# A change to a kernel

A Trainium2 kernel in raw Bass. Each change is traced through the code before it is run; then its result is given, and at the end why.

## The inputs

From the reference program:

~~~python
D_MODEL = 1024
BATCH = 1
SEQ = 512
DEPTH = 1
DEC_BATCH = 8
DEC_SEQ = 16
PAST_LEN = 1024
CHUNK = 64
CONV_W = 4
LRU_WIDTH = 1024
LRU_HEADS = 8
LRU_BLOCK = LRU_WIDTH // LRU_HEADS
LRU_C = 8.0
D_INNER = 2 * D_MODEL
SSD_HEAD_DIM = 64
SSD_HEADS = D_INNER // SSD_HEAD_DIM
SSD_GROUPS = 4
HEADS_PER_GROUP = SSD_HEADS // SSD_GROUPS
D_STATE = 128
SSD_CONV_DIM = D_INNER + 2 * SSD_GROUPS * D_STATE
N_BRANCH = 2
FFN_DIM = 2816
EPS = 1e-6
IN_COLS = 2 * LRU_WIDTH + D_INNER + SSD_CONV_DIM + SSD_HEADS + N_BRANCH * D_MODEL
kernel_name = 'hybrid_rglru_ssd_macaron_stream_step'
~~~

The reference program's inputs, by name, type and shape:

~~~text
x_prompt: float32 [1, 512, 1024]
x_sample: float32 [8, 16, 1024]
state_lru_conv: float32 [1, 8, 3, 1024]
state_lru_h: float32 [1, 8, 1024]
state_ssd_conv: float32 [1, 8, 3, 3072]
state_ssd_h: float32 [1, 8, 32, 64, 128]
norm_ffn1_g: float32 [1, 1024]
ffn1_w_up: float32 [1, 1024, 5632]
ffn1_w_down: float32 [1, 2816, 1024]
norm_mix_g: float32 [1, 1024]
w_in: float32 [1, 1024, 9248]
b_gate: float32 [1, 2048]
lru_conv_w: float32 [1, 4, 1024]
lru_conv_b: float32 [1, 1024]
lru_w_rg: float32 [1, 8, 128, 128]
lru_b_rg: float32 [1, 1024]
lru_w_ig: float32 [1, 8, 128, 128]
lru_b_ig: float32 [1, 1024]
lru_lambda: float32 [1, 1024]
ssd_conv_w: float32 [1, 4, 3072]
ssd_conv_b: float32 [1, 3072]
ssd_dt_bias: float32 [1, 32]
ssd_A_log: float32 [1, 32]
ssd_D: float32 [1, 32]
ssd_norm_g: float32 [1, 2048]
w_br_lru: float32 [1, 1024, 1024]
w_br_ssd: float32 [1, 2048, 1024]
w_out: float32 [1, 1024, 1024]
norm_ffn2_g: float32 [1, 1024]
ffn2_w_up: float32 [1, 1024, 5632]
ffn2_w_down: float32 [1, 2816, 1024]
norm_final_g: float32 [1024]
~~~

## The kernel

This version passes the check below. Parts that the changes do not touch are left out, as marked.

~~~python
from contextlib import ExitStack
import concourse.bass as bass
from concourse import mybir
F32 = mybir.dt.float32
F32R = mybir.dt.float32r
ACT = mybir.ActivationFunctionType
ALU = mybir.AluOpType
P = 128
D_MODEL = 1024
SEQ, DEC_B, DEC_L = 512, 8, 16
TOK = SEQ + DEC_B * DEC_L
HALF = TOK // 2
KT = D_MODEL // P
NT = TOK // P
FFN = 2816
FFN_GROUPS = [8, 8, 6]
HEADS, HD, NS = 32, 64, 128
GROUPS, HPG = 4, 8
PAIRS = HPG // 2
D_INNER = 2048
CONV_TILES = KT + 24
COL_GATE, COL_Z, COL_XBC, COL_DT, COL_MIX = 1024, 2048, 4096, 7168, 7200
HIST = 3
EXT_P = HIST + SEQ
EXT = EXT_P + DEC_B * (HIST + DEC_L)
TAIL = HIST * (1 + DEC_B)
EPS = 1e-6
TINY = 1e-30
GELU_C, GELU_A = 0.7978845608028654, 0.044715
UP_UNITS = [2 * n for n in FFN_GROUPS]
FFN_UNITS = sum(UP_UNITS) + 8 * len(FFN_GROUPS)
PRE_OUTS = 2 + 2 * NT
U_FFN1, O_FFN1 = 0, PRE_OUTS
U_LRU, O_LRU = U_FFN1 + FFN_UNITS, O_FFN1 + FFN_UNITS
U_DT, O_DT = U_LRU + 2 * KT, O_LRU + 2 * KT
GRP_UNITS, GRP_OUTS = 18, 30
UG_Z, UG_MIX, UG_BR = 6, 10, 14
OG_Z = 6
OG_MIX = (10, 15, 20, 21)
OG_OLD, OG_NEW = (11, 16), (13, 18)
OG_BR = 22
U_GRP, O_GRP = U_DT + 1, O_DT + 1
U_MRG, O_MRG = U_GRP + GROUPS * GRP_UNITS, O_GRP + GROUPS * GRP_OUTS
U_OUT, O_OUT = U_MRG + KT, O_MRG + KT
O_TAIL = O_OUT + KT
TAIL_OUTS = 5
U_FFN2, O_FFN2 = U_OUT + KT, O_TAIL + TAIL_OUTS
U_END, O_FIN = U_FFN2 + FFN_UNITS, O_FFN2 + FFN_UNITS
V_SCW, V_SCB, V_LCB = 0, 96, 120
V_LCW, V_BR, V_BI, V_LAM, V_NF1, V_NMIX, V_NF2, V_SNG, V_BG = (128 + x for x in (0, 32, 40, 48, 56, 64, 72, 80, 96))
V_SET1 = 112
def norm_index(kind):
    return {"ffn1": 0, "mix": 1, "grp": 2, "ffn2": 2 + GROUPS}[kind]
SQ_FFN1, SQ_MIX, SQ_GRP, SQ_FFN2 = 0, KT, 2 * KT, 2 * KT + GROUPS * PAIRS
LV_P, LV_Q, LV_LA, LV_IX, LV_V, LV_U0, LV_AH, LV_U1, LV_A0, LV_SCAN, LV_Y = range(1, 12)
LV = 11
LA_G2, LA_TR, LA_TI, LA_TG, LA_A, LA_T2, LA_A2, LA_SQ = range(1, 9)
LA = 8
SA_BT, SA_L, SA_ES = 1, 2, 3
SA = 3
SV_CBM, SV_XD, SV_XDD, SV_G, SV_T1, SV_T2, SV_Y, SV_H0, SV_H1 = range(1, 10)
SV, SV_GRP = 9, 4 * 9 + 7
SP_XT, SP_CB, SP_SEG, SP_YD, SP_E, SP_YO, SP_ST = range(1, 8)
SP, SP_GRP = 7, 4 * 7 + 6
DT_V, DT_A = 16, 8
N_PARAMS, N_CONST = 17, 18
SEMAPHORES = """const xin0 xin1 xin2 xin3 xin4 params w_in0 w_in1 w_hi_done w_lo_done out_ready out_free
sq_done sq_summed rs_act rs_step xn_done xh_done xl_done ff_th ff_hi ff_lo start_v start_a
hist_in ext_in conv tail_in wg_in gates_mm lru_v lru_a htail_in spill e_out eg_in
dt_v dt_a dt_p gtr xb_th xb_out z_th z_out eq_mm eq_cp m_built ht_zero ssd_p ssd_a ssd_v bseq
h0_in hs_step hs_out hp_mm hp_cp hp_out yz acc_zero gate_th gate_out gate_in0 gate_in1 mg_b mg_v yl_hi_done yl_lo_done
mh_done ml_done reload tails_out gfin fin_a fin_v y_dma""".split()
def feature_tile(buf, i):
    return buf[:, bass.ds(i, 1), :].rearrange("p o n -> p (o n)")
def halves(ap):
    return ap.rearrange("p (h c) -> p h c", h=2)
def sampled(ap):
    return ap.rearrange("p (b c) -> p b c", b=DEC_B)
def layer(nc, x_prompt, x_sample, state_lru_conv, state_lru_h, state_ssd_conv, state_ssd_h,
# ... lines 80 to 86 left out
    with ctx:
        def sb(stack, name, shape, dt=F32):
            return stack.enter_context(nc.sbuf_tensor(name, shape, dt))
        s = {n: ctx.enter_context(nc.semaphore(n)) for n in SEMAPHORES}
        resid = sb(ctx, "resid", [P, KT, TOK])
        act_hi = sb(ctx, "act_hi", [P, KT, TOK], F32R)
        act_lo = sb(ctx, "act_lo", [P, KT, TOK], F32R)
# ... lines 94 to 97 left out
        ones = sb(ctx, "ones", [P, P])
# ... lines 99 to 111 left out
        squares = sb(ctx, "squares", [P, 2, TOK])
        rstd = sb(ctx, "rstd", [P, TOK])
        rtmp = sb(ctx, "rtmp", [P, TOK])
        rvar = sb(ctx, "rvar", [P, TOK])
# ... lines 116 to 127 left out
            tail_rows = sb(sc, "tail_rows", [TAIL, CONV_TILES * P])
            htail_rows = sb(sc, "htail_rows", [1 + DEC_B, D_MODEL])
# ... lines 130 to 133 left out
        mix = ExitStack()
# ... lines 135 to 161 left out
        eq = sb(mix, "eq", [P, PAIRS * (DEC_B + 1)])
        xf = sb(mix, "xf", [P, PAIRS + 2, TOK])
# ... lines 164 to 178 left out
        y_t = squares[:, 0, 0:512].rearrange("p (q l) -> p q l", q=PAIRS)
# ... lines 180 to 183 left out
        pu = [ctx.enter_context(nc.psum_tensor(f"pu{i}", [P, 2, 512], F32)) for i in range(2)]
        pn = [ctx.enter_context(nc.psum_tensor(f"pn{i}", [P, 2, 512], F32)) for i in range(2)]
        x_spill = nc.dram_tensor("x_spill", [P, KT * TOK], F32, kind="Internal").ap()
        e_spill = nc.dram_tensor("e_spill", [HEADS, TOK], F32, kind="Internal").ap()
        gate_spill = nc.dram_tensor("gate_spill", [KT, P, 2 * TOK], F32, kind="Internal").ap()
        gate_buf = (rtmp[:, :], ext[:, HIST:HIST + TOK], ext[:, HIST:HIST + TOK], rtmp[:, :])
        def v(col, n=1):
            return vec[:, bass.ds(col, n)]
        def out(o):
            return pu[o % 2][:, :, 0:HALF]
        FFNS = ((U_FFN1, O_FFN1, 0, ffn1_w_up[0], ffn1_w_down[0]),
                (U_FFN2, O_FFN2, 22, ffn2_w_up[0], ffn2_w_down[0]))
        W_IN = w_in[0]
# ... lines 197 to 199 left out
        def ffn_plan(u, o, ci):
            for gi, n in enumerate(FFN_GROUPS):
                yield gi, n, u, o, ci, u + 2 * n, o + 2 * n
                u, o, ci = u + 2 * n + KT, o + 2 * n + KT, ci + n
# ... lines 204 to 206 left out
            def load(k, base, per, i, src, nk=KT, wide=False):
                side = (base + k) % 2
                if not (isinstance(i, int) and base + per * i + k < 2):
                    sp.wait_ge(s["w_lo_done"], per * i + (base + k - 1))
                dst = w_raw[:, side, 0:nk, :]
                if wide:
                    dst = w_raw[:, side, :, :].rearrange("p (k two) c -> p k (two c)", two=2)
                sp.dma_start(dst, src).then_inc(s[f"w_in{side}"], 16)
            def cols(w, c, k0=0, nk=KT, width=P):
                return w[k0 * P:(k0 + nk) * P, bass.ds(c, width)].rearrange("(k p) c -> p k c", p=P)
# ... lines 217 to 272 left out
        def _(pool):
            steps = [0]
            def chain(ins):
                steps[0] += 1
                ins.then_inc(s["const"], 1)
                pool.wait_ge(s["const"], steps[0])
# ... lines 279 to 306 left out
            def history(n, c):
                pool.wait_ge(s["conv"], n * 7 + 1)
                dst = ext[:, EXT_P:EXT].rearrange("p (b c) -> p b c", b=DEC_B)[:, :, 0:HIST]
                src = hist[:, bass.ds(c, 1), :].rearrange("p o (b w) -> p (o b) w", b=DEC_B)
                pool.tensor_copy(dst, src).then_inc(s["hist_in"], 1)
            def last_rows(n, c):
                pool.wait_ge(s["ext_in"], n * 3 + 3)
                dst = tail[:, bass.ds(c, 1), :].rearrange("p o w -> p (o w)")
                pool.tensor_copy(dst[:, 0:HIST], ext[:, SEQ:EXT_P]).then_inc(s["tail_in"], 1)
                src = ext[:, EXT_P:EXT].rearrange("p (b c) -> p b c", b=DEC_B)[:, :, DEC_L:DEC_L + HIST]
                pool.tensor_copy(dst[:, HIST:TAIL].rearrange("p (b w) -> p b w", b=DEC_B), src).then_inc(s["tail_in"], 1)
                pool.wait_ge(s["tail_in"], n * 2 + 2)
# ... lines 319 to 338 left out
                def load_state(qq):
                    for a in range(2):
                        pool.dma_start(h0[:, a, :, :], h_src[bass.ds(g * PAIRS + (2 * qq + a), 1)].rearrange(
                            "o r b n -> r (o b) n")).then_inc(s["h0_in"], 16)
# ... lines 343 to 364 left out
                pool.wait_ge(s["hs_out"], g * 64 + 64)
                pool.wait_ge(s["hp_out"], g * 16 + 16)
                pool.wait_ge(s["gate_out"], g * 64 + 48)
            pool.wait_ge(s["out_free"], O_OUT)
            pool.dma_start(x_res[:, :, :].rearrange("p k t -> p (k t)"), x_spill).then_inc(s["reload"], 16)
            pool.wait_ge(s["out_free"], O_TAIL + TAIL_OUTS)
            pool.dma_start(lru_conv_p[0, 0], tail_rows[0:HIST, 0:D_MODEL]).then_inc(s["tails_out"], 16)
            pool.dma_start(ssd_conv_p[0, 0], tail_rows[0:HIST, D_MODEL:]).then_inc(s["tails_out"], 16)
            pool.dma_start(lru_conv_s[0].rearrange("b w c -> (b w) c"), tail_rows[HIST:TAIL, 0:D_MODEL]).then_inc(s["tails_out"], 16)
            pool.dma_start(ssd_conv_s[0].rearrange("b w c -> (b w) c"), tail_rows[HIST:TAIL, D_MODEL:]).then_inc(s["tails_out"], 16)
# ... lines 375 to 380 left out
        def _(pe):
            def open_out(o):
                if not (isinstance(o, int) and o < 2):
                    pe.wait_ge(s["out_free"], o - 1)
            def products(dst, side, tiles, hi, lo, ready=None):
                n, at, ins = 3 * len(tiles), 0, None
                for k, c in tiles:
                    if ready:
                        ready(k)
                    for w, a in ((w_hi, hi), (w_hi, lo), (w_lo, hi)):
                        for h in range(2):
                            ins = pe.matmul(dst[:, h, :], w[:, side, c, :], a[:, k, h * HALF:(h + 1) * HALF],
                                            start=(at == 0), stop=(at == n - 1))
                        at += 1
                ins.then_inc(s["out_ready"], 1)
            def unit(ub, ob, per_u, per_o, i, hi, lo, nk=KT, ready=None):
                pe.wait_ge(s["w_lo_done"], i * per_u + (ub + 1))
                open_out(i * per_o + ob)
                products(out(ob), ub % 2, [(t, t) for t in range(nk)], hi, lo, ready)
            def norm_sum(sq0, count):
                for k in range(count):
                    pe.wait_ge(s["sq_done"], sq0 + (k + 1))
                    for h in range(2):
                        ins = pe.matmul(pn[0][:, h, 0:HALF], ones[:, :],
                                        squares[:, k % 2, h * HALF:(h + 1) * HALF],
                                        start=(k == 0), stop=(k == count - 1))
                    ins.then_inc(s["sq_summed"], 1)
            def ffn(u, o, ci, sq0):
                norm_sum(sq0, KT)
                def cut(k):
                    pe.wait_ge(s["xl_done"], sq0 + (k + 1))
                for gi, n, uu, ou, cc, ud, od in ffn_plan(u, o, ci):
                    with pe.Fori(0, n) as i:
                        for k in range(2):
                            unit(uu + k, ou + k, 2, 2, i, act_hi, act_lo,
                                 ready=cut if gi == 0 and k == 0 else None)
                    def hidden(k):
                        if k >= n - 2:
                            pe.wait_ge(s["ff_lo"], cc + (k + 1))
                    with pe.Fori(0, KT // 2) as i:
                        for k in range(2):
                            unit(ud + k, od + k, 2, 2, i, h_hi, h_lo, n, ready=hidden if k == 0 else None)
# ... lines 423 to 440 left out
            for c in range(KT):
                ins = pe.transpose(pu[1][:, 1, c * DEC_B:(c + 1) * DEC_B], h0_rows[:, c * P:(c + 1) * P],
                                   ident[0:DEC_B, 0:DEC_B])
            ins.then_inc(s["out_ready"], 1)
            ffn(U_FFN1, O_FFN1, 0, SQ_FFN1)
            norm_sum(SQ_MIX, KT)
            with pe.Fori(0, KT) as j:
                for k in range(2):
                    unit(U_LRU + k, O_LRU + k, 2, 2, j, act_hi, act_lo,
                         ready=(lambda t: pe.wait_ge(s["xl_done"], SQ_MIX + t + 1)) if k == 0 else None)
                pe.wait_ge(s["wg_in"], j * 32 + 32)
                pe.wait_ge(s["conv"], j * 7 + 8)
# ... lines 453 to 472 left out
            with pe.Fori(0, GROUPS) as g:
                def grp_unit(k, nk=KT):
                    unit(U_GRP + k, O_GRP + k, GRP_UNITS, GRP_OUTS, g, act_hi, act_lo)
                def sv(t, step):
                    pe.wait_ge(s["ssd_v"], g * SV_GRP + (SV * t + step))
                def scores(t):
                    tile = slice(t * P, (t + 1) * P)
                    if t == 0:
                        pe.wait_ge(s["xb_out"], g * 6 + 6)
                    else:
                        sv(t - 1, SV_Y)
                    for q in range(PAIRS):
                        ins = pe.transpose(pn[0][:, 0, q * P:(q + 1) * P], xf[:, q, tile], ident[:, :])
                    ins.then_inc(s["ssd_p"], 1)
# ... lines 487 to 502 left out
                def inner(t):
                    sv(t, SV_G)
                    for h in range(HPG):
                        r = HD * (h % 2)
                        ins = pe.matmul(pn[0][r:r + HD, 0, (h // 2) * P:(h // 2 + 1) * P], xd[:, h, :], lmat[:, h, :],
                                        start=True, stop=True)
                    ins.then_inc(s["ssd_p"], 1)
                    for q in range(PAIRS):
                        ins = pe.matmul(pn[1][:, 0, q * P:(q + 1) * P], sel[:, q, :], e_g[:, t * P:(t + 1) * P],
                                        start=True, stop=True)
                    ins.then_inc(s["ssd_p"], 1)
                def gate_unit(f):
                    unit(U_GRP + UG_MIX + f, O_GRP + OG_MIX[f], GRP_UNITS, GRP_OUTS, g, act_hi, act_lo)
# ... lines 516 to 550 left out
                for qq in range(2):
# ... lines 552 to 567 left out
                    for a in range(2):
# ... lines 569 to 571 left out
                        for b in range(2):
                            ins = pe.matmul(pu[o % 2][:, b, :], xdd[:, 2 * q:2 * q + 2, :].rearrange("p h d -> p (h d)"),
                                            b_seq[:, 4 * b:4 * b + 4, :].rearrange("p b n -> p (b n)"),
                                            start=True, stop=True)
                        ins.then_inc(s["out_ready"], 1)
                    gate_unit(1 + qq)
                norm_sum(g * PAIRS + SQ_GRP, PAIRS)
                gate_unit(3)
                for r in range(4):
                    pe.wait_ge(s["w_lo_done"], g * GRP_UNITS + (U_GRP + UG_BR + r + 1))
# ... lines 582 to 587 left out
            with pe.Fori(0, KT // 2) as i:
                for m in range(2):
                    unit(U_MRG + m, O_MRG + m, 2, 2, i, yl_hi, yl_lo,
                         ready=(lambda t: pe.wait_ge(s["yl_lo_done"], t + 1)) if m == 0 else None)
            with pe.Fori(0, KT // 2) as i:
                for k in range(2):
                    unit(U_OUT + k, O_OUT + k, 2, 2, i, act_hi, act_lo,
                         ready=(lambda t: pe.wait_ge(s["ml_done"], t + 1)) if k == 0 else None)
            for a in range(4):
                o = O_TAIL + a
                open_out(o)
# ... lines 599 to 603 left out
            for b in range(KT):
                ins = pe.transpose(pu[o % 2][0:1 + DEC_B, b // 4, (b % 4) * P:(b % 4 + 1) * P], h_tail[:, b, :], ident[:, :])
            ins.then_inc(s["out_ready"], 1)
            ffn(U_FFN2, O_FFN2, 22, SQ_FFN2)
            pe.wait_ge(s["out_free"], O_FIN)
            for t in range(NT):
                o = O_FIN + t
# ... lines 611 to 615 left out
        def _(act):
            def cut_weights(u, per, i):
                side = u % 2
                act.wait_ge(s[f"w_in{side}"], i * (8 * per) + 16 * (u // 2 + 1))
                act.activation(w_hi[:, side, :, :], w_raw[:, side, :, :], ACT.Copy).then_inc(s["w_hi_done"], 1)
            def take(u, o, per_u, per_o, i, ahead=True):
                act.wait_ge(s["out_ready"], i * per_o + (o + 1))
                if ahead:
                    cut_weights(u + 2, per_u, i)
            def norm(n, sq0, src, count, scale, ready):
                for k in range(count):
                    ready(k)
                    if k >= 2:
                        act.wait_ge(s["sq_summed"], sq0 + (k - 1))
                    act.activation(squares[:, k % 2, :], src[:, k, :], ACT.Square).then_inc(s["sq_done"], 1)
                act.wait_ge(s["sq_summed"], sq0 + count)
                act.activation(halves(rtmp[:, :]), pn[0][:, :, 0:HALF], ACT.Ln, scale=scale,
                               bias=eps_col[:, 0:1]).then_inc(s["rs_act"], 1)
                act.wait_ge(s["rs_act"], n * 2 + 1)
                act.activation(rstd[:, :], rtmp[:, :], ACT.Exp, scale=-0.5).then_inc(s["rs_act"], 1)
            def norm_cut(sq0, count, hi):
                for k in range(count):
                    act.wait_ge(s["xn_done"], sq0 + (k + 1))
                    act.activation(hi[:, k, :], squares[:, k % 2, :], ACT.Copy).then_inc(s["xh_done"], 1)
            def ffn(u, o, ci, n_norm, sq0, final):
                norm(n_norm, sq0, resid, KT, 1.0 / D_MODEL, lambda k: act.wait_ge(s["out_free"], o))
                norm_cut(sq0, KT, act_hi)
                for gi, n, uu, ou, cc, ud, od in ffn_plan(u, o, ci):
                    with act.Fori(0, n) as i:
                        take(uu, ou, 2, 2, i)
                        act.activation(halves(ff_t[:, :]), out(ou), ACT.Tanh, scale=0.5).then_inc(s["ff_th"], 1)
                        take(uu + 1, ou + 1, 2, 2, i)
                        act.wait_ge(s["out_free"], i * 2 + (ou + 2))
                        act.activation(feature_tile(h_hi, i), ff_h[:, :], ACT.Copy).then_inc(s["ff_hi"], 1)
                    last = final and gi == len(FFN_GROUPS) - 1
                    with act.Fori(0, KT // 2 - (1 if last else 0)) as i:
                        for k in range(2):
                            take(ud + k, od + k, 2, 2, i)
            rows = [(ssd_conv_w[0].rearrange("w (k p) -> (w k) p", p=P), 0, 0),
                    (ssd_conv_b[0].rearrange("(k p) -> k p", p=P), 0, V_SCB),
                    (lru_conv_b[0].rearrange("(k p) -> k p", p=P), 0, V_LCB),
                    (lru_conv_w[0].rearrange("w (k p) -> (w k) p", p=P), 1, V_LCW - 128)]
# ... lines 658 to 675 left out
            act.wait_ge(s["start_a"], 1)
            act.activation(lam_t[:, 1, :], lam_t[:, 0, :], ACT.Exp, scale=-1.0).then_inc(s["start_a"], 1)
            act.wait_ge(s["start_v"], 2)
            act.activation(lam_t[:, 3, :], lam_t[:, 2, :], ACT.Ln).then_inc(s["start_a"], 1)
            ffn(U_FFN1, O_FFN1, 0, 0, SQ_FFN1, False)
            norm(1, SQ_MIX, resid, KT, 1.0 / D_MODEL, lambda k: act.wait_ge(s["out_free"], O_LRU))
            norm_cut(SQ_MIX, KT, act_hi)
            def to_ext(o, per_o, i, n):
                act.wait_ge(s["hist_in"], n + 2)
                act.activation(ext[:, HIST:HIST + HALF], pu[o % 2][:, 0, 0:HALF], ACT.Copy).then_inc(s["ext_in"], 1)
                act.activation(ext[:, HIST + HALF:EXT_P], pu[o % 2][:, 1, 0:SEQ - HALF], ACT.Copy).then_inc(s["ext_in"], 1)
                act.activation(ext[:, EXT_P:EXT].rearrange("p (b c) -> p b c", b=DEC_B)[:, :, HIST:],
                               sampled(pu[o % 2][:, 1, SEQ - HALF:HALF]), ACT.Copy).then_inc(s["ext_in"], 1)
            with act.Fori(0, KT) as j:
                def lv(step):
                    act.wait_ge(s["lru_v"], j * LV + step)
                def la(step):
                    act.wait_ge(s["lru_a"], j * LA + step)
# ... lines 694 to 726 left out
            with act.Fori(0, GROUPS) as g:
                def silu_z(q):
                    k = UG_Z + q
                    take(U_GRP + k, O_GRP + k, GRP_UNITS, GRP_OUTS, g)
                    act.wait_ge(s["out_free"], g * GRP_OUTS + (O_GRP + k))
                    act.activation(halves(rtmp[:, :]), out(O_GRP + k), ACT.Tanh, scale=0.5).then_inc(s["z_th"], 1)
                def gate(f):
                    m, kind = divmod(f, 2)
                    o = O_GRP + OG_MIX[f]
                    take(U_GRP + UG_MIX + f, o, GRP_UNITS, GRP_OUTS, g)
                    act.wait_ge(s["out_free"], g * GRP_OUTS + o)
                    if f > 0:
                        act.wait_ge(s["gate_out"], g * 64 + 16 * f)
                    act.activation(halves(gate_buf[f]), out(o), ACT.Tanh, scale=0.5,
                                   bias=v(g * 2 + (V_BG + kind * KT + m))).then_inc(s["gate_th"], 1)
                def gate_store(f):
                    m, kind = divmod(f, 2)
                    act.wait_ge(s["out_free"], g * GRP_OUTS + (O_GRP + OG_MIX[f] + 1))
                    act.dma_start(gate_spill[bass.ds(g * 2 + m, 1), :, kind * TOK:(kind + 1) * TOK].rearrange(
                        "o p t -> p (o t)"), gate_buf[f]).then_inc(s["gate_out"], 16)
# ... lines 747 to 774 left out
                    if qq == 0:
                        gate(1)
                        gate_store(1)
                def squared(k):
                    act.wait_ge(s["yz"], g * PAIRS + (k + 1))
                    if k == 2:
                        gate(2)
                        gate_store(2)
                norm(g + 2, g * PAIRS + SQ_GRP, xf, PAIRS, 0.25 / 512, squared)
                norm_cut(g * PAIRS + SQ_GRP, PAIRS, yn_hi)
                gate(3)
                gate_store(3)
# ... lines 787 to 792 left out
            with act.Fori(0, KT // 2) as i:
                for m in range(2):
                    take(U_MRG + m, O_MRG + m, 2, 2, i)
            for k in range(KT):
                act.wait_ge(s["mg_v"], k + 3)
                act.activation(act_hi[:, k, :], resid[:, k, :], ACT.Copy).then_inc(s["mh_done"], 1)
            with act.Fori(0, KT // 2) as i:
                for k in range(2):
                    take(U_OUT + k, O_OUT + k, 2, 2, i)
            ffn(U_FFN2, O_FFN2, 22, 2 + GROUPS, SQ_FFN2, True)
            for t in range(NT):
                act.wait_ge(s["out_ready"], O_FIN + t + 1)
                if t:
                    act.wait_ge(s["fin_a"], 2 * t - 1)
# ... lines 807 to 811 left out
        def _(dve):
            def stt(dst, a, scalar, b, op0, op1):
                return dve.scalar_tensor_tensor(out=dst, in0=a, scalar=scalar, in1=b, op0=op0, op1=op1)
            def cut_weights(u, per, i):
                side = u % 2
                dve.wait_ge(s["w_hi_done"], i * per + (u + 1))
                dve.tensor_tensor(w_lo[:, side, :, :], w_raw[:, side, :, :], w_hi[:, side, :, :].bitcast(F32),
                                  ALU.subtract).then_inc(s["w_lo_done"], 1)
            def take(u, o, per_u, per_o, i, ahead=True):
                if ahead:
                    cut_weights(u + 2, per_u, i)
                dve.wait_ge(s["out_ready"], i * per_o + (o + 1))
            def norm(n, sq0, src, count, scale, gain, hi, lo):
                dve.wait_ge(s["rs_act"], n * 2 + 2)
                var, r, t = rvar[:, :], rstd[:, :], rtmp[:, :]
                steps = [lambda: dve.tensor_scalar(halves(var), pn[0][:, :, 0:HALF], scale, EPS, ALU.mult, ALU.add),
                         lambda: dve.tensor_tensor(t, var, r, ALU.mult),
                         lambda: dve.tensor_tensor(t, t, r, ALU.mult),
                         lambda: dve.tensor_scalar(t, t, -0.5, 1.5, ALU.mult, ALU.add),
                         lambda: dve.tensor_tensor(r, r, t, ALU.mult)]
                for j, step in enumerate(steps):
                    step().then_inc(s["rs_step"], 1)
                    dve.wait_ge(s["rs_step"], n * 5 + (j + 1))
                def rest(k):
                    dve.wait_ge(s["xh_done"], sq0 + (k + 1))
                    dve.tensor_tensor(lo[:, k, :], squares[:, k % 2, :], hi[:, k, :].bitcast(F32),
                                      ALU.subtract).then_inc(s["xl_done"], 1)
                for k in range(count):
                    if k >= 2:
                        rest(k - 2)
                        dve.wait_ge(s["xl_done"], sq0 + (k - 1))
                    stt(squares[:, k % 2, :], src[:, k, :], v(gain(k)), r, ALU.mult, ALU.mult).then_inc(s["xn_done"], 1)
                for k in range(count - 2, count):
                    rest(k)
            def ffn(u, o, ci, n_norm, sq0, gain, final):
                norm(n_norm, sq0, resid, KT, 1.0 / D_MODEL, lambda k: gain + k, act_hi, act_lo)
                for gi, n, uu, ou, cc, ud, od in ffn_plan(u, o, ci):
                    with dve.Fori(0, n) as i:
                        take(uu, ou, 2, 2, i)
                        dve.wait_ge(s["ff_th"], i + (cc + 1))
                        stt(halves(ff_a[:, :]), halves(ff_t[:, :]), 1.0, out(ou), ALU.add, ALU.mult).then_inc(s["out_free"], 1)
                        take(uu + 1, ou + 1, 2, 2, i)
                        dve.wait_ge(s["out_free"], i * 2 + (ou + 1))
                        dve.tensor_tensor(halves(ff_h[:, :]), halves(ff_a[:, :]), out(ou + 1), ALU.mult).then_inc(s["out_free"], 1)
                        dve.wait_ge(s["ff_hi"], i + (cc + 1))
                        dve.tensor_tensor(feature_tile(h_lo, i), ff_h[:, :], feature_tile(h_hi, i).bitcast(F32),
                                          ALU.subtract).then_inc(s["ff_lo"], 1)
                    last = final and gi == len(FFN_GROUPS) - 1
                    def down(i, k, ahead=True):
                        take(ud + k, od + k, 2, 2, i, ahead)
                        r = halves(feature_tile(resid, i * 2 + k))
                        stt(r, out(od + k), 0.25, r, ALU.mult, ALU.add).then_inc(s["out_free"], 1)
                    with dve.Fori(0, KT // 2 - (1 if last else 0)) as i:
                        for k in range(2):
                            down(i, k)
                    if last:
                        for k in range(2):
                            down(KT // 2 - 1, k, False)
            def chained(name, base, ins, j):
                ins.then_inc(s[name], 1)
                dve.wait_ge(s[name], base + j)
# ... lines 873 to 882 left out
            dve.tensor_copy(hist[:, :, :].rearrange("p (b c) w -> p b (c w)", b=2), pu[0][:, :, 0:384]).then_inc(s["out_free"], 1)
            dve.wait_ge(s["out_ready"], 2 * NT + 2)
            chained("start_v", 0, dve.tensor_copy(vec[:, :], pu[1][:, 0, 0:240]), 1)
            dve.tensor_copy(h0_lru[:, :, :].rearrange("p k b -> p (k b)"), pu[1][:, 1, 0:KT * DEC_B]).then_inc(s["out_free"], 1)
# ... lines 887 to 897 left out
            chained("start_v", 0, dve.tensor_scalar(lru_c[:, :], lt[7], -4.0, None, ALU.mult), 9)
            for n, (a, b) in enumerate(((V_SCW, V_SCB + 24), (V_BR, V_BI + KT), (V_SNG, V_BG + 2 * KT))):
                chained("start_v", 0, dve.tensor_scalar(vec[:, a:b], vec[:, a:b], 0.5, None, ALU.mult), 10 + n)
            ffn(U_FFN1, O_FFN1, 0, 0, SQ_FFN1, V_NF1, False)
            norm(1, SQ_MIX, resid, KT, 1.0 / D_MODEL, lambda k: V_NMIX + k, act_hi, act_lo)
            dve.wait_ge(s["spill"], 16)
            def convolve(dst, n, per_o, i, o, w, step, bias):
                dve.wait_ge(s["ext_in"], n * 3 + 3)
                es_ = ext[:, EXT_P:EXT].rearrange("p (b c) -> p b c", b=DEC_B)
                dp, ds = dst[:, 0:SEQ], sampled(dst[:, SEQ:TOK])
                dve.tensor_scalar(dp, ext[:, 0:SEQ], v(w), v(bias), ALU.mult, ALU.add).then_inc(s["out_free"], 1)
# ... lines 909 to 918 left out
                def lv(step):
                    dve.wait_ge(s["lru_v"], j * LV + step)
                def la(step):
                    dve.wait_ge(s["lru_a"], j * LA + step)
                def done(ins):
                    ins.then_inc(s["lru_v"], 1)
# ... lines 925 to 952 left out
            dve.tensor_scalar(halves(dt_x[:, :]), out(O_DT)[0:HEADS], head_vec[:, 0:1], None, ALU.add).then_inc(s["out_free"], 1)
# ... lines 954 to 973 left out
            with dve.Fori(0, GROUPS) as g:
                def done(ins):
                    ins.then_inc(s["ssd_v"], 1)
                def sp_(t, step):
                    dve.wait_ge(s["ssd_p"], g * SP_GRP + (SP * t + step))
                def sa(t, step):
                    dve.wait_ge(s["ssd_a"], g * (SA * NT) + (SA * t + step))
                def sv(t, step):
                    dve.wait_ge(s["ssd_v"], g * SV_GRP + (SV * t + step))
                def per_head(ap):
                    return ap.unsqueeze(2).to_broadcast([P, HPG, HD])
                def silu_z(q):
                    k = UG_Z + q
                    take(U_GRP + k, O_GRP + k, GRP_UNITS, GRP_OUTS, g)
                    dve.wait_ge(s["z_th"], g * PAIRS + (q + 1))
                    stt(halves(sz[:, q, :]), halves(rtmp[:, :]), 1.0, out(O_GRP + k), ALU.add, ALU.mult).then_inc(s["out_free"], 1)
                def gate(f):
                    take(U_GRP + UG_MIX + f, O_GRP + OG_MIX[f], GRP_UNITS, GRP_OUTS, g)
                    dve.wait_ge(s["gate_th"], g * 4 + (f + 1))
                    dve.tensor_scalar(gate_buf[f], gate_buf[f], 1.0, None, ALU.add).then_inc(s["out_free"], 1)
# ... lines 994 to 1002 left out
                for t in range(NT):
# ... lines 1004 to 1034 left out
                                dve.tensor_tensor(hv, hv, pu[o % 2][:, :, :], ALU.add).then_inc(s["out_free"], 1)
# ... lines 1036 to 1041 left out
                    sv(t, SV_T1)
                    done(dve.tensor_tensor(yv, yv, pn[0][:, 0, :], ALU.add))
                    sv(t, SV_T2)
                    for q in range(PAIRS):
                        c = q * (DEC_B + 1) + DEC_B
                        ins = stt(xf[:, q, tile], xf[:, q, tile], eq[:, c:c + 1], y_t[:, q, :], ALU.mult, ALU.add)
                    done(ins)
                    if t < NT - 1:
                        done(dve.tensor_tensor(ht[:, :, :], ht[:, :, :], per_head(e_tot[:, t, bass.ds(g * HPG, HPG)]), ALU.mult))
                        sv(t, SV_H0)
                        sp_(t, SP_ST)
                        hv = ht[:, :, :].rearrange("p h d -> p (h d)")
                        done(dve.tensor_tensor(hv, hv, pn[1][:, 1, :], ALU.add))
                    if t == NT - 2:
                        dve.wait_ge(s["hp_mm"], g + 1)
                        dve.tensor_copy(hp_rows[:, :, :].rearrange("p q n -> p (q n)"), pn[1][:, 1, :]).then_inc(s["hp_cp"], 1)
                sv(NT - 1, SV_Y)
                for q in range(PAIRS):
                    dve.tensor_tensor(xf[:, q, :], xf[:, q, :], sz[:, q, :], ALU.mult).then_inc(s["yz"], 1)
                gate(2)
                norm(g + 2, g * PAIRS + SQ_GRP, xf, PAIRS, 0.25 / 512, lambda k: g * PAIRS + (V_SNG + k), yn_hi, yn_lo)
                gate(3)
                dve.wait_ge(s["acc_zero"], 1)
# ... lines 1065 to 1071 left out
                        dve.tensor_tensor(acc, acc, out(o), ALU.add).then_inc(s["out_free"], 1)
# ... lines 1073 to 1078 left out
            with dve.Fori(0, KT // 2) as i:
                for m in range(2):
# ... lines 1081 to 1084 left out
                    dve.tensor_tensor(halves(m_a[:, :]), halves(gates[:, m, 0:TOK]), out(O_MRG + m), ALU.mult).then_inc(s["out_free"], 1)
                    dve.wait_ge(s["out_free"], i * 2 + (O_MRG + m + 1))
                    dve.wait_ge(s["mg_b"], i * 2 + (m + 1))
                    dve.tensor_tensor(feature_tile(resid, i * 2 + m), m_a[:, :], m_b[:, :], ALU.add).then_inc(s["mg_v"], 1)
            for k in range(KT):
                dve.wait_ge(s["mh_done"], k + 1)
                dve.tensor_tensor(act_lo[:, k, :], resid[:, k, :], act_hi[:, k, :].bitcast(F32), ALU.subtract).then_inc(s["ml_done"], 1)
            dve.wait_ge(s["reload"], 16)
            dve.wait_ge(s["ml_done"], KT)
            with dve.Fori(0, KT // 2) as i:
                for k in range(2):
                    take(U_OUT + k, O_OUT + k, 2, 2, i)
                    stt(halves(feature_tile(resid, i * 2 + k)), out(O_OUT + k), 0.5,
                        halves(feature_tile(x_res, i * 2 + k)), ALU.mult, ALU.add).then_inc(s["out_free"], 1)
            for a in range(5):
                o = O_TAIL + a
                dve.wait_ge(s["out_ready"], o + 1)
                dst, rows_ = (tail_rows[:, a * D_MODEL:(a + 1) * D_MODEL], TAIL) if a < 4 else (htail_rows[:, :], 1 + DEC_B)
                dve.tensor_copy(dst.rearrange("p (b c) -> p b c", b=2), pu[o % 2][0:rows_, :, :]).then_inc(s["out_free"], 1)
            ffn(U_FFN2, O_FFN2, 22, 2 + GROUPS, SQ_FFN2, V_NF2, True)
            dve.wait_ge(s["gfin"], 16)
            for t in range(NT):
# ... lines 1107 to 1119 left out
_INS = ['x_prompt', 'x_sample', 'state_lru_conv', 'state_lru_h', 'state_ssd_conv', 'state_ssd_h',
# ... lines 1121 to 1124 left out
_OUTS = [(1, SEQ, D_MODEL), (DEC_B, DEC_L, D_MODEL),
         (1, 1, HIST, D_MODEL), (1, 1, D_MODEL), (1, 1, HIST, 24 * P), (1, 1, HEADS, HD, NS),
         (1, DEC_B, HIST, D_MODEL), (1, DEC_B, D_MODEL), (1, DEC_B, HIST, 24 * P), (1, DEC_B, HEADS, HD, NS)]
def kernel(**inputs):
# ... lines 1129 to 1134 left out
    for name in _INS:
        a = _np.ascontiguousarray(inputs[name])
        arrays[f"in_{name}_dram"] = a
        args.append(nc.dram_tensor(f"in_{name}_dram", a.shape, _mybir.dt.from_np(a.dtype), kind="ExternalInput").ap())
    for i, shape in enumerate(_OUTS):
        args.append(nc.dram_tensor(f"out_{i}_dram", shape, _mybir.dt.float32, kind="ExternalOutput").ap())
# ... lines 1141 to 1144 left out
~~~

## The check

Each version is built for the chip and then run in the instruction-level simulator with its race detector on. The run must end, and the outputs must be finite and agree with the reference within bounds. A version can fail by a data race, a semaphore race, a deadlock, NaN or inf, wrong values, a read of memory that it has not written, or a refusal by the build. The simulator fills memory that was never written with NaN and refuses most reads of bytes that still belong to an earlier tile.

## Change 1, to the kernel above

~~~diff
--- before.py
+++ after.py
@@ -41,16 +41,13 @@
 OG_BR = 22
 U_GRP, O_GRP = U_DT + 1, O_DT + 1
 U_MRG, O_MRG = U_GRP + GROUPS * GRP_UNITS, O_GRP + GROUPS * GRP_OUTS
-U_OUT, O_OUT = U_MRG + KT, O_MRG + KT
-O_TAIL = O_OUT + KT
-TAIL_OUTS = 5
-U_FFN2, O_FFN2 = U_OUT + KT, O_TAIL + TAIL_OUTS
+O_TAIL, TAIL_OUTS = O_MRG + KT, 5
+U_OUT, O_OUT = U_MRG + KT, O_TAIL + TAIL_OUTS
+U_FFN2, O_FFN2 = U_OUT + KT, O_OUT + KT
 U_END, O_FIN = U_FFN2 + FFN_UNITS, O_FFN2 + FFN_UNITS
 V_SCW, V_SCB, V_LCB = 0, 96, 120
 V_LCW, V_BR, V_BI, V_LAM, V_NF1, V_NMIX, V_NF2, V_SNG, V_BG = (128 + x for x in (0, 32, 40, 48, 56, 64, 72, 80, 96))
 V_SET1 = 112
-def norm_index(kind):
-    return {"ffn1": 0, "mix": 1, "grp": 2, "ffn2": 2 + GROUPS}[kind]
 SQ_FFN1, SQ_MIX, SQ_GRP, SQ_FFN2 = 0, KT, 2 * KT, 2 * KT + GROUPS * PAIRS
 LV_P, LV_Q, LV_LA, LV_IX, LV_V, LV_U0, LV_AH, LV_U1, LV_A0, LV_SCAN, LV_Y = range(1, 12)
 LV = 11
@@ -58,14 +55,15 @@
 LA = 8
 SA_BT, SA_L, SA_ES = 1, 2, 3
 SA = 3
-SV_CBM, SV_XD, SV_XDD, SV_G, SV_T1, SV_T2, SV_Y, SV_H0, SV_H1 = range(1, 10)
-SV, SV_GRP = 9, 4 * 9 + 7
+SV_CBM, SV_XD, SV_XDD, SV_G, SV_T1, SV_T2, SV_H0, SV_H1, SV_Y = range(1, 10)
+SV, SV_Y_LAST = 9, 7
+SV_GRP = 4 * SV + SV_Y_LAST
 SP_XT, SP_CB, SP_SEG, SP_YD, SP_E, SP_YO, SP_ST = range(1, 8)
 SP, SP_GRP = 7, 4 * 7 + 6
 DT_V, DT_A = 16, 8
 N_PARAMS, N_CONST = 17, 18
 SEMAPHORES = """const xin0 xin1 xin2 xin3 xin4 params w_in0 w_in1 w_hi_done w_lo_done out_ready out_free
-sq_done sq_summed rs_act rs_step xn_done xh_done xl_done ff_th ff_hi ff_lo start_v start_a
+sq_clear sq_done sq_added sq_summed rs_act rs_step xn_done xh_done xl_done ff_th ff_hi ff_lo start_v start_a
 hist_in ext_in conv tail_in wg_in gates_mm lru_v lru_a htail_in spill e_out eg_in
 dt_v dt_a dt_p gtr xb_th xb_out z_th z_out eq_mm eq_cp m_built ht_zero ssd_p ssd_a ssd_v bseq
 h0_in hs_step hs_out hp_mm hp_cp hp_out yz acc_zero gate_th gate_out gate_in0 gate_in1 mg_b mg_v yl_hi_done yl_lo_done
@@ -365,7 +363,7 @@
                 pool.wait_ge(s["hs_out"], g * 64 + 64)
                 pool.wait_ge(s["hp_out"], g * 16 + 16)
                 pool.wait_ge(s["gate_out"], g * 64 + 48)
-            pool.wait_ge(s["out_free"], O_OUT)
+            pool.wait_ge(s["out_free"], O_TAIL)
             pool.dma_start(x_res[:, :, :].rearrange("p k t -> p (k t)"), x_spill).then_inc(s["reload"], 16)
             pool.wait_ge(s["out_free"], O_TAIL + TAIL_OUTS)
             pool.dma_start(lru_conv_p[0, 0], tail_rows[0:HIST, 0:D_MODEL]).then_inc(s["tails_out"], 16)
@@ -397,16 +395,14 @@
                 pe.wait_ge(s["w_lo_done"], i * per_u + (ub + 1))
                 open_out(i * per_o + ob)
                 products(out(ob), ub % 2, [(t, t) for t in range(nk)], hi, lo, ready)
-            def norm_sum(sq0, count):
-                for k in range(count):
-                    pe.wait_ge(s["sq_done"], sq0 + (k + 1))
-                    for h in range(2):
-                        ins = pe.matmul(pn[0][:, h, 0:HALF], ones[:, :],
-                                        squares[:, k % 2, h * HALF:(h + 1) * HALF],
-                                        start=(k == 0), stop=(k == count - 1))
-                    ins.then_inc(s["sq_summed"], 1)
+            def norm_sum(sq_end):
+                pe.wait_ge(s["sq_added"], sq_end)
+                for h in range(2):
+                    ins = pe.matmul(pn[0][:, h, 0:HALF], ones[:, :], rvar[:, h * HALF:(h + 1) * HALF],
+                                    start=True, stop=True)
+                ins.then_inc(s["sq_summed"], 1)
             def ffn(u, o, ci, sq0):
-                norm_sum(sq0, KT)
+                norm_sum(sq0 + KT)
                 def cut(k):
                     pe.wait_ge(s["xl_done"], sq0 + (k + 1))
                 for gi, n, uu, ou, cc, ud, od in ffn_plan(u, o, ci):
@@ -443,7 +439,7 @@
                                    ident[0:DEC_B, 0:DEC_B])
             ins.then_inc(s["out_ready"], 1)
             ffn(U_FFN1, O_FFN1, 0, SQ_FFN1)
-            norm_sum(SQ_MIX, KT)
+            norm_sum(SQ_MIX + KT)
             with pe.Fori(0, KT) as j:
                 for k in range(2):
                     unit(U_LRU + k, O_LRU + k, 2, 2, j, act_hi, act_lo,
@@ -480,7 +476,7 @@
                     if t == 0:
                         pe.wait_ge(s["xb_out"], g * 6 + 6)
                     else:
-                        sv(t - 1, SV_Y)
+                        sv(t - 1, SV_T2)
                     for q in range(PAIRS):
                         ins = pe.transpose(pn[0][:, 0, q * P:(q + 1) * P], xf[:, q, tile], ident[:, :])
                     ins.then_inc(s["ssd_p"], 1)
@@ -575,7 +571,7 @@
                                             start=True, stop=True)
                         ins.then_inc(s["out_ready"], 1)
                     gate_unit(1 + qq)
-                norm_sum(g * PAIRS + SQ_GRP, PAIRS)
+                norm_sum(g * PAIRS + (SQ_GRP + PAIRS))
                 gate_unit(3)
                 for r in range(4):
                     pe.wait_ge(s["w_lo_done"], g * GRP_UNITS + (U_GRP + UG_BR + r + 1))
@@ -589,10 +585,6 @@
                 for m in range(2):
                     unit(U_MRG + m, O_MRG + m, 2, 2, i, yl_hi, yl_lo,
                          ready=(lambda t: pe.wait_ge(s["yl_lo_done"], t + 1)) if m == 0 else None)
-            with pe.Fori(0, KT // 2) as i:
-                for k in range(2):
-                    unit(U_OUT + k, O_OUT + k, 2, 2, i, act_hi, act_lo,
-                         ready=(lambda t: pe.wait_ge(s["ml_done"], t + 1)) if k == 0 else None)
             for a in range(4):
                 o = O_TAIL + a
                 open_out(o)
@@ -604,6 +596,10 @@
             for b in range(KT):
                 ins = pe.transpose(pu[o % 2][0:1 + DEC_B, b // 4, (b % 4) * P:(b % 4 + 1) * P], h_tail[:, b, :], ident[:, :])
             ins.then_inc(s["out_ready"], 1)
+            with pe.Fori(0, KT // 2) as i:
+                for k in range(2):
+                    unit(U_OUT + k, O_OUT + k, 2, 2, i, act_hi, act_lo,
+                         ready=(lambda t: pe.wait_ge(s["ml_done"], t + 1)) if k == 0 else None)
             ffn(U_FFN2, O_FFN2, 22, SQ_FFN2)
             pe.wait_ge(s["out_free"], O_FIN)
             for t in range(NT):
@@ -622,13 +618,12 @@
                 act.wait_ge(s["out_ready"], i * per_o + (o + 1))
                 if ahead:
                     cut_weights(u + 2, per_u, i)
-            def norm(n, sq0, src, count, scale, ready):
-                for k in range(count):
-                    ready(k)
-                    if k >= 2:
-                        act.wait_ge(s["sq_summed"], sq0 + (k - 1))
-                    act.activation(squares[:, k % 2, :], src[:, k, :], ACT.Square).then_inc(s["sq_done"], 1)
-                act.wait_ge(s["sq_summed"], sq0 + count)
+            def square_tile(sq, side, src):
+                if not (isinstance(sq, int) and sq < 2):
+                    act.wait_ge(s["sq_added"], sq - 1)
+                act.activation(squares[:, side, :], src, ACT.Square).then_inc(s["sq_done"], 1)
+            def norm_rstd(n, scale):
+                act.wait_ge(s["sq_summed"], n + 1)
                 act.activation(halves(rtmp[:, :]), pn[0][:, :, 0:HALF], ACT.Ln, scale=scale,
                                bias=eps_col[:, 0:1]).then_inc(s["rs_act"], 1)
                 act.wait_ge(s["rs_act"], n * 2 + 1)
@@ -638,7 +633,7 @@
                     act.wait_ge(s["xn_done"], sq0 + (k + 1))
                     act.activation(hi[:, k, :], squares[:, k % 2, :], ACT.Copy).then_inc(s["xh_done"], 1)
             def ffn(u, o, ci, n_norm, sq0, final):
-                norm(n_norm, sq0, resid, KT, 1.0 / D_MODEL, lambda k: act.wait_ge(s["out_free"], o))
+                norm_rstd(n_norm, 1.0 / D_MODEL)
                 norm_cut(sq0, KT, act_hi)
                 for gi, n, uu, ou, cc, ud, od in ffn_plan(u, o, ci):
                     with act.Fori(0, n) as i:
@@ -651,6 +646,9 @@
                     with act.Fori(0, KT // 2 - (1 if last else 0)) as i:
                         for k in range(2):
                             take(ud + k, od + k, 2, 2, i)
+                            if gi == len(FFN_GROUPS) - 1 and not final:
+                                act.wait_ge(s["out_free"], i * 2 + (od + k + 1))
+                                square_tile(i * 2 + (SQ_MIX + k), k, feature_tile(resid, i * 2 + k))
             rows = [(ssd_conv_w[0].rearrange("w (k p) -> (w k) p", p=P), 0, 0),
                     (ssd_conv_b[0].rearrange("(k p) -> k p", p=P), 0, V_SCB),
                     (lru_conv_b[0].rearrange("(k p) -> k p", p=P), 0, V_LCB),
@@ -677,8 +675,11 @@
             act.activation(lam_t[:, 1, :], lam_t[:, 0, :], ACT.Exp, scale=-1.0).then_inc(s["start_a"], 1)
             act.wait_ge(s["start_v"], 2)
             act.activation(lam_t[:, 3, :], lam_t[:, 2, :], ACT.Ln).then_inc(s["start_a"], 1)
+            act.wait_ge(s["out_free"], 2 * NT)
+            for k in range(KT):
+                square_tile(SQ_FFN1 + k, k % 2, resid[:, k, :])
             ffn(U_FFN1, O_FFN1, 0, 0, SQ_FFN1, False)
-            norm(1, SQ_MIX, resid, KT, 1.0 / D_MODEL, lambda k: act.wait_ge(s["out_free"], O_LRU))
+            norm_rstd(1, 1.0 / D_MODEL)
             norm_cut(SQ_MIX, KT, act_hi)
             def to_ext(o, per_o, i, n):
                 act.wait_ge(s["hist_in"], n + 2)
@@ -775,12 +776,12 @@
                     if qq == 0:
                         gate(1)
                         gate_store(1)
-                def squared(k):
+                for k in range(PAIRS):
                     act.wait_ge(s["yz"], g * PAIRS + (k + 1))
-                    if k == 2:
-                        gate(2)
-                        gate_store(2)
-                norm(g + 2, g * PAIRS + SQ_GRP, xf, PAIRS, 0.25 / 512, squared)
+                    square_tile(g * PAIRS + (SQ_GRP + k), k % 2, xf[:, k, :])
+                gate(2)
+                gate_store(2)
+                norm_rstd(g + 2, 0.25 / 512)
                 norm_cut(g * PAIRS + SQ_GRP, PAIRS, yn_hi)
                 gate(3)
                 gate_store(3)
@@ -793,12 +794,14 @@
             with act.Fori(0, KT // 2) as i:
                 for m in range(2):
                     take(U_MRG + m, O_MRG + m, 2, 2, i)
-            for k in range(KT):
-                act.wait_ge(s["mg_v"], k + 3)
-                act.activation(act_hi[:, k, :], resid[:, k, :], ACT.Copy).then_inc(s["mh_done"], 1)
+                    act.wait_ge(s["mg_v"], i * 2 + (m + 3))
+                    act.activation(feature_tile(act_hi, i * 2 + m), feature_tile(resid, i * 2 + m),
+                                   ACT.Copy).then_inc(s["mh_done"], 1)
             with act.Fori(0, KT // 2) as i:
                 for k in range(2):
                     take(U_OUT + k, O_OUT + k, 2, 2, i)
+                    act.wait_ge(s["out_free"], i * 2 + (O_OUT + k + 1))
+                    square_tile(i * 2 + (SQ_FFN2 + k), k, feature_tile(resid, i * 2 + k))
             ffn(U_FFN2, O_FFN2, 22, 2 + GROUPS, SQ_FFN2, True)
             for t in range(NT):
                 act.wait_ge(s["out_ready"], O_FIN + t + 1)
@@ -821,17 +824,24 @@
                 if ahead:
                     cut_weights(u + 2, per_u, i)
                 dve.wait_ge(s["out_ready"], i * per_o + (o + 1))
+            def clear_sum(n):
+                dve.memset(rvar[:, :], 0.0).then_inc(s["sq_clear"], 1)
+                dve.wait_ge(s["sq_clear"], n + 1)
+            def add_square(sq, side):
+                dve.wait_ge(s["sq_done"], sq + 1)
+                dve.tensor_tensor(rvar[:, :], rvar[:, :], squares[:, side, :], ALU.add).then_inc(s["sq_added"], 1)
+                dve.wait_ge(s["sq_added"], sq + 1)
             def norm(n, sq0, src, count, scale, gain, hi, lo):
+                var, r, t = rvar[:, :], rstd[:, :], rtmp[:, :]
+                def step(j, ins):
+                    ins.then_inc(s["rs_step"], 1)
+                    dve.wait_ge(s["rs_step"], n * 4 + j)
+                dve.wait_ge(s["rs_act"], n * 2 + 1)
+                step(1, dve.tensor_scalar(halves(var), pn[0][:, :, 0:HALF], -0.5 * scale, -0.5 * EPS, ALU.mult, ALU.add))
                 dve.wait_ge(s["rs_act"], n * 2 + 2)
-                var, r, t = rvar[:, :], rstd[:, :], rtmp[:, :]
-                steps = [lambda: dve.tensor_scalar(halves(var), pn[0][:, :, 0:HALF], scale, EPS, ALU.mult, ALU.add),
-                         lambda: dve.tensor_tensor(t, var, r, ALU.mult),
-                         lambda: dve.tensor_tensor(t, t, r, ALU.mult),
-                         lambda: dve.tensor_scalar(t, t, -0.5, 1.5, ALU.mult, ALU.add),
-                         lambda: dve.tensor_tensor(r, r, t, ALU.mult)]
-                for j, step in enumerate(steps):
-                    step().then_inc(s["rs_step"], 1)
-                    dve.wait_ge(s["rs_step"], n * 5 + (j + 1))
+                step(2, dve.tensor_tensor(t, var, r, ALU.mult))
+                step(3, dve.tensor_tensor(t, t, r, ALU.mult))
+                step(4, stt(r, t, 1.5, r, ALU.add, ALU.mult))
                 def rest(k):
                     dve.wait_ge(s["xh_done"], sq0 + (k + 1))
                     dve.tensor_tensor(lo[:, k, :], squares[:, k % 2, :], hi[:, k, :].bitcast(F32),
@@ -861,6 +871,10 @@
                         take(ud + k, od + k, 2, 2, i, ahead)
                         r = halves(feature_tile(resid, i * 2 + k))
                         stt(r, out(od + k), 0.25, r, ALU.mult, ALU.add).then_inc(s["out_free"], 1)
+                        if gi == len(FFN_GROUPS) - 1 and not final:
+                            add_square(i * 2 + (SQ_MIX + k), k)
+                    if gi == len(FFN_GROUPS) - 1 and not final:
+                        clear_sum(1)
                     with dve.Fori(0, KT // 2 - (1 if last else 0)) as i:
                         for k in range(2):
                             down(i, k)
@@ -898,6 +912,9 @@
             chained("start_v", 0, dve.tensor_scalar(lru_c[:, :], lt[7], -4.0, None, ALU.mult), 9)
             for n, (a, b) in enumerate(((V_SCW, V_SCB + 24), (V_BR, V_BI + KT), (V_SNG, V_BG + 2 * KT))):
                 chained("start_v", 0, dve.tensor_scalar(vec[:, a:b], vec[:, a:b], 0.5, None, ALU.mult), 10 + n)
+            clear_sum(0)
+            for k in range(KT):
+                add_square(SQ_FFN1 + k, k % 2)
             ffn(U_FFN1, O_FFN1, 0, 0, SQ_FFN1, V_NF1, False)
             norm(1, SQ_MIX, resid, KT, 1.0 / D_MODEL, lambda k: V_NMIX + k, act_hi, act_lo)
             dve.wait_ge(s["spill"], 16)
@@ -1042,22 +1059,25 @@
                     sv(t, SV_T1)
                     done(dve.tensor_tensor(yv, yv, pn[0][:, 0, :], ALU.add))
                     sv(t, SV_T2)
-                    for q in range(PAIRS):
-                        c = q * (DEC_B + 1) + DEC_B
-                        ins = stt(xf[:, q, tile], xf[:, q, tile], eq[:, c:c + 1], y_t[:, q, :], ALU.mult, ALU.add)
-                    done(ins)
                     if t < NT - 1:
                         done(dve.tensor_tensor(ht[:, :, :], ht[:, :, :], per_head(e_tot[:, t, bass.ds(g * HPG, HPG)]), ALU.mult))
                         sv(t, SV_H0)
                         sp_(t, SP_ST)
                         hv = ht[:, :, :].rearrange("p h d -> p (h d)")
                         done(dve.tensor_tensor(hv, hv, pn[1][:, 1, :], ALU.add))
+                    for q in range(PAIRS):
+                        c = q * (DEC_B + 1) + DEC_B
+                        ins = stt(xf[:, q, tile], xf[:, q, tile], eq[:, c:c + 1], y_t[:, q, :], ALU.mult, ALU.add)
+                    done(ins)
                     if t == NT - 2:
                         dve.wait_ge(s["hp_mm"], g + 1)
                         dve.tensor_copy(hp_rows[:, :, :].rearrange("p q n -> p (q n)"), pn[1][:, 1, :]).then_inc(s["hp_cp"], 1)
-                sv(NT - 1, SV_Y)
+                sv(NT - 1, SV_Y_LAST)
                 for q in range(PAIRS):
                     dve.tensor_tensor(xf[:, q, :], xf[:, q, :], sz[:, q, :], ALU.mult).then_inc(s["yz"], 1)
+                clear_sum(g + 2)
+                for q in range(PAIRS):
+                    add_square(g * PAIRS + (SQ_GRP + q), q % 2)
                 gate(2)
                 norm(g + 2, g * PAIRS + SQ_GRP, xf, PAIRS, 0.25 / 512, lambda k: g * PAIRS + (V_SNG + k), yn_hi, yn_lo)
                 gate(3)
@@ -1086,21 +1106,23 @@
                     dve.wait_ge(s["out_free"], i * 2 + (O_MRG + m + 1))
                     dve.wait_ge(s["mg_b"], i * 2 + (m + 1))
                     dve.tensor_tensor(feature_tile(resid, i * 2 + m), m_a[:, :], m_b[:, :], ALU.add).then_inc(s["mg_v"], 1)
-            for k in range(KT):
-                dve.wait_ge(s["mh_done"], k + 1)
-                dve.tensor_tensor(act_lo[:, k, :], resid[:, k, :], act_hi[:, k, :].bitcast(F32), ALU.subtract).then_inc(s["ml_done"], 1)
+                    dve.wait_ge(s["mh_done"], i * 2 + (m + 1))
+                    dve.tensor_tensor(feature_tile(act_lo, i * 2 + m), feature_tile(resid, i * 2 + m),
+                                      feature_tile(act_hi, i * 2 + m).bitcast(F32), ALU.subtract).then_inc(s["ml_done"], 1)
+            for a in range(5):
+                o = O_TAIL + a
+                dve.wait_ge(s["out_ready"], o + 1)
+                dst, rows_ = (tail_rows[:, a * D_MODEL:(a + 1) * D_MODEL], TAIL) if a < 4 else (htail_rows[:, :], 1 + DEC_B)
+                dve.tensor_copy(dst.rearrange("p (b c) -> p b c", b=2), pu[o % 2][0:rows_, :, :]).then_inc(s["out_free"], 1)
             dve.wait_ge(s["reload"], 16)
             dve.wait_ge(s["ml_done"], KT)
+            clear_sum(2 + GROUPS)
             with dve.Fori(0, KT // 2) as i:
                 for k in range(2):
                     take(U_OUT + k, O_OUT + k, 2, 2, i)
                     stt(halves(feature_tile(resid, i * 2 + k)), out(O_OUT + k), 0.5,
                         halves(feature_tile(x_res, i * 2 + k)), ALU.mult, ALU.add).then_inc(s["out_free"], 1)
-            for a in range(5):
-                o = O_TAIL + a
-                dve.wait_ge(s["out_ready"], o + 1)
-                dst, rows_ = (tail_rows[:, a * D_MODEL:(a + 1) * D_MODEL], TAIL) if a < 4 else (htail_rows[:, :], 1 + DEC_B)
-                dve.tensor_copy(dst.rearrange("p (b c) -> p b c", b=2), pu[o % 2][0:rows_, :, :]).then_inc(s["out_free"], 1)
+                    add_square(i * 2 + (SQ_FFN2 + k), k)
             ffn(U_FFN2, O_FFN2, 22, 2 + GROUPS, SQ_FFN2, V_NF2, True)
             dve.wait_ge(s["gfin"], 16)
             for t in range(NT):
~~~

### Trace

1. The diff in order.
- Constants: the tail outputs now precede the OUT units in numbering. `norm_index` is dropped.
- `SV_*`: SV_H0, SV_H1, SV_Y become 7, 8, 9, with SV_Y_LAST = 7.
- Semaphores: `sq_clear` and `sq_added` are added.
- Pool: the reload waits for O_TAIL.
- PE: `norm_sum` is one product of `ones` and `rvar` into pn[0]. `scores` waits for SV_T2. The tail transposes move before OUT.
- ACT: squares move into `square_tile`, `norm_rstd` follows, and the act_hi cut moves into the merge loop.
- DVE: `clear_sum`, `add_square` and a four-step norm arrive. Y moves after H1, ml moves into the merge loop, and the tail copies move before `reload`.

2. Output numbers. PRE_OUTS = 2 + 10 = 12 and FFN_UNITS = 44 + 24 = 68. So O_LRU = 80, O_DT = 96, O_GRP = 97, O_MRG = 217, O_TAIL = 225, O_OUT = 230, O_FFN2 = 238, O_FIN = 306. Formerly O_OUT was 225, so Pool's reload still waits for 225. PE issues merge, tail, OUT, and DVE frees them in the same sequence. `open_out(230)` waits for 229, which frees output 228 in pu[0]. The weight units keep U_OUT = U_MRG + KT, so `take(u + 2)` in the merge still cuts OUT weights.

3. Sum counters. One increment of `sq_added` comes per tile: FFN1 gives 1..8, MIX 9..16, group g gives 17+4g..20+4g, FFN2 33..40. `norm_sum` waits for 8, 16, 20+4g and 40. `sq_summed` now rises once per norm; `norm_rstd` waits for n + 1 with n = 0, 1, 2..5, 6. `sq_clear` follows the same n. All agree.

4. Who fills `rvar` before PE reads it? `dve.memset(rvar[:, :], 0.0)` with a wait, then adds that each wait for their own increment. The matmul takes 320 fp32 columns per half, each half in its own bank with start=True. The Trainium skill's PSUM page states that such a first matmul clears bits over its bank and overwrites, so no earlier contents survive. The sum equals the old accumulation up to rounding.

5. Can `squares` be overwritten early? Tile sq waits for `sq_added` at sq - 1. Tile 2 waits for 1, which is tile 0 consumed; tile 9 waits for 8; tile 39 waits for 38. At the start of a set the slot was last read by `rest` of the previous norm. For MIX, PE waited for all xl_done before the FFN products whose out_ready DVE took, and ACT then waits on out_free. Before FFN2 the same chain runs through later products. In a group `y_t` is squares side 0; its last read is the Y step, and DVE waits for SV_Y_LAST before yz, which ACT awaits.

6. FFN1 start: ACT waits for out_free 10 rather than 12. The x tiles are outputs 0..9; the last three printed copies are hist, vec and h0_lru, so resid comes from the first ten. The copies of those ten are left out; DVE adds afterwards wait for sq_done.

7. FFN1's last down loop, i = 0: ACT takes od, cuts unit ud + 2, waits for out_free od + 1, squares tile 0. DVE cuts ud + 2, frees od, then waits for sq_done 9. ACT's cut precedes its wait, so no cycle. k = 1 waits for od + 2 and sq_added 8. At i = 2, k = 0 ACT waits for sq_added 11, meaning tile 2 of the set is added. At i = 3 tile 15 waits for 14. FFN2 is excluded by `not final`. OUT has the same shape.

8. The norm steps. DVE now reads pn[0] after rs_act 2n + 1, when the Ln that reads pn[0] has finished; Exp touches only rtmp and rstd. Does DVE overwrite rvar under PE? sq_summed precedes Ln, so no. rtmp is written only after 2n + 2. Algebra: var = -0.5(m + eps), t = var·r·r, r = (t + 1.5)r, the same Newton step. Immediate 1.5 is a scalar operand; rs_step uses 4 per norm and base 4n.

9. The ssd_v order. For t = 0..3 the nine increments are five, T2 6, H0 7, H1 8, Y 9. At t = 4 H is skipped, so Y is 7; SV_GRP = 36 + 7 = 43. `scores(t)` at T2: the add from pn[0] is complete, and the transposes read xf tile t while Y writes tile t - 1. Loss of the Y wait therefore costs nothing in the printed part; the rest of `scores` is left out. Rewriting y_t at t + 1 comes after ssd_v waits that include Y. H0 still stands behind the T2 wait as before; H1 waits for H0 and SP_ST. The copy after hp_mm reads pn[1] bank 1 once PE has written it; the line by which PE waits for H1 is left out.

10. Group order around gate(2). ACT: four squares, gate 2, norm. DVE: yz, clear, four adds, gate 2, norm. PE: gate unit 2, then norm_sum, then gate unit 3. PE's gate unit 2 needs an earlier cut and a free output, not the squares. DVE's gate cut waits for ACT's, which follows the squares DVE has already added. No cycle. rtmp is rewritten by Ln after gate 1 waited for gate_out 16.

11. Merge loop. `mg_v` carries an offset of two: i = 0, m = 0 waits for 3, and i = 3, m = 1 waits for 10. ACT cuts act_hi and DVE waits for mh_done 1..8, then writes act_lo. PE reads yl_hi and yl_lo here. Its last printed read of act_hi was gate unit 3, whose output ACT already took. The allocation of yl is left out, and no printed line puts it in act.

12. Tail copies ahead of `reload`. DVE formerly waited for `reload`, which Pool issues behind hs_out, hp_out and gate_out. tail_rows is entered on `sc` and the printed group buffers eq and xf on `mix`, so an overlay is conceivable. Their addresses and the remaining waits are left out, so this stays open as a residual danger. Printed consumers are settled: PE's merge reads precede tail out_ready, and DVE itself waits for its merge products through `out_free` and `mg_b`. The DMAs out wait for out_free 230, and x_res is read only after reload.

13. Both new semaphores are incremented by DVE alone with monotone waits; the count remains far below 256. All new operands are on DVE, ACT or PE, and legal.

14. Weighing. No printed line yields a fault. The riskiest new access is the tail copy before the reload wait, for which only placement decides; the riskiest sharing that can be followed is `squares`, closed by `act.wait_ge(s["sq_added"], sq - 1)`. The forecast is a pass, with the tail overlay as the main doubt and a data race as its form.

Verdict before the run: it passes the check (chance of passing: 66 in 100).

### Result

The version passed the check.

## Why change 1 passed

A near version failed with a data race:

~~~text
PsumBankConflict: PSUM bank conflict (core 0): Activation READ(pn0) and the earlier DVE READ(pn0) both use PSUM bank 4, partitions 0-31, and nothing orders them: the earlier instruction is DVE instruction #38 and engine Activation is only synchronized with DVE instructions through #37.
[cut]
~~~

From that version to this one:

~~~diff
--- before.py
+++ after.py
@@ -57,5 +57,6 @@
 SA = 3
 SV_CBM, SV_XD, SV_XDD, SV_G, SV_T1, SV_T2, SV_H0, SV_H1, SV_Y = range(1, 10)
-SV, SV_GRP = 9, 4 * 9 + 7
+SV, SV_Y_LAST = 9, 7
+SV_GRP = 4 * SV + SV_Y_LAST
 SP_XT, SP_CB, SP_SEG, SP_YD, SP_E, SP_YO, SP_ST = range(1, 8)
 SP, SP_GRP = 7, 4 * 7 + 6
@@ -836,5 +837,5 @@
                     ins.then_inc(s["rs_step"], 1)
                     dve.wait_ge(s["rs_step"], n * 4 + j)
-                dve.wait_ge(s["sq_summed"], n + 1)
+                dve.wait_ge(s["rs_act"], n * 2 + 1)
                 step(1, dve.tensor_scalar(halves(var), pn[0][:, :, 0:HALF], -0.5 * scale, -0.5 * EPS, ALU.mult, ALU.add))
                 dve.wait_ge(s["rs_act"], n * 2 + 2)
@@ -1072,5 +1073,5 @@
                         dve.wait_ge(s["hp_mm"], g + 1)
                         dve.tensor_copy(hp_rows[:, :, :].rearrange("p q n -> p (q n)"), pn[1][:, 1, :]).then_inc(s["hp_cp"], 1)
-                sv(NT - 1, SV_Y)
+                sv(NT - 1, SV_Y_LAST)
                 for q in range(PAIRS):
                     dve.tensor_tensor(xf[:, q, :], xf[:, q, :], sz[:, q, :], ALU.mult).then_inc(s["yz"], 1)
~~~

The place most easily broken is the early read of the sum in `norm`. DVE's `step(1, dve.tensor_scalar(halves(var), pn[0][:, :, 0:HALF], ...))` and ACT's `Ln` in `norm_rstd` both read pn[0]. The passing version puts `dve.wait_ge(s["rs_act"], n * 2 + 1)` first; that count is the increment on the Ln itself, so DVE reads only after Ln has completed.

The near version had `dve.wait_ge(s["sq_summed"], n + 1)`, the same event ACT awaits, so both engines could read pn[0] together. Its message names Activation READ(pn0) and DVE READ(pn0) in bank 4 with nothing ordering them; it prints no source line, but the wait before step 1 is the only differing line that adds an order between two readers of pn[0], and in the printed code ACT reads pn[0] only in Ln. The rule is in the message and in the Trainium skill's PSUM page: two engines may not access one bank and quadrant at once, reads against reads included.

The old kernel was protected because its first DVE step waited for `rs_act` at n * 2 + 2.

The other differing lines replace `sv(NT - 1, SV_Y)`. With SV_Y = 9 and NT - 1 = 4 that asks for 4 * 9 + 9 = 45 in the first group, while a group gives only 4 * 9 + 7 = 43; SV_Y_LAST = 7 asks for 43. A hang from the near version's line is likely, but the message shown is the bank conflict.

On a chip. No chip run of this version is shown, and a pass in the simulator leaves that open.

The trace in hindsight. Step 8 decided it: it orders DVE's read of pn[0] after "rs_act 2n + 1, when the Ln that reads pn[0] has finished". It guards rvar and does not name the bank conflict, but its order is the one that prevents it. Step 9 recounts rightly: 9 per tile, Y at 7 in the last, SV_GRP 43. Step 6 rests on left-out resid copies, step 9 on the unseen rest of `scores` and the wait before hp_mm, steps 11 and 12 on unseen placement. The pass settles, for the simulator, step 12's doubt about tail copies ahead of `reload`.

To carry over. When a change lets a second engine read a PSUM result earlier, check that its wait counts the other reader's completion, not just the producer's, since two reads of one bank and quadrant also collide.
